# A change to a kernel

A Trainium2 kernel in raw Bass. Each change is traced through the code before it is run; then its result is given, and at the end why.

## The inputs

From the reference program:

~~~python
D_MODEL = 1024
BATCH = 1
SEQ = 256
DEPTH = 2
DEC_BATCH = 8
DEC_SEQ = 16
PAST_LEN = 128
CHUNK = 64
Q_BLOCK = 128
N_EVEN = (DEPTH + 1) // 2
N_ODD = DEPTH // 2
FOX_HEADS = 8
FOX_HD = 64
RET_HEADS = 4
RET_DK = 64
RET_DV = 128
ROPE_BASE = 10000.0
CONV_W = 31
CONV_CH = D_MODEL
N_GROUPS = 4
EXP_PER_GROUP = 8
TOP_K = 2
D_EXPERT = 256
EPS = 1e-6
FOX_W = FOX_HEADS * FOX_HD
RET_QK_W = RET_HEADS * RET_DK
RET_V_W = RET_HEADS * RET_DV
MIX_IN = 3 * FOX_W + FOX_HEADS + 2 * RET_QK_W + 2 * RET_V_W
MIX_OUT = FOX_W + RET_V_W
kernel_name = "hybrid_stream_encoder_step"
F32 = jnp.float32
_drawn_inputs = setup_inputs
def setup_inputs(seed: int = 0) -> dict:
    key = jax.random.key(seed)
    ks = list(jax.random.split(key, 32))
    def nrm(i, shape, scale):
        return scale * jax.random.normal(ks[i], shape, F32)
    return {
        'x_prompt': nrm(0, (BATCH, SEQ, D_MODEL), 1.0),
        'x_sample': nrm(1, (DEC_BATCH, DEC_SEQ, D_MODEL), 1.0),
        'cache_fox_k': nrm(2, (N_EVEN, DEC_BATCH, PAST_LEN, FOX_HEADS, FOX_HD), 1.0),
        'cache_fox_v': nrm(3, (N_EVEN, DEC_BATCH, PAST_LEN, FOX_HEADS, FOX_HD), 1.0),
        'cache_fox_logf': jax.nn.log_sigmoid(2.0 + nrm(4, (N_EVEN, DEC_BATCH, PAST_LEN, FOX_HEADS), 1.0)),
        'state_ret': nrm(5, (N_EVEN, DEC_BATCH, RET_HEADS, RET_DK, RET_DV), 0.5),
        'cache_conv': nrm(6, (N_ODD, DEC_BATCH, CONV_W - 1, CONV_CH), 0.5),
        'norm_mix': 1.0 + nrm(7, (DEPTH, D_MODEL), 0.02),
        'norm_ffn': 1.0 + nrm(8, (DEPTH, D_MODEL), 0.02),
        'w_in_mix': nrm(9, (N_EVEN, D_MODEL, MIX_IN), D_MODEL ** -0.5),
        'b_forget': 2.0 + nrm(10, (N_EVEN, FOX_HEADS), 0.5),
        'fox_q_gain': 1.0 + nrm(11, (N_EVEN, FOX_HD), 0.02),
        'fox_k_gain': 1.0 + nrm(12, (N_EVEN, FOX_HD), 0.02),
        'ret_gn_gain': 1.0 + nrm(13, (N_EVEN, RET_V_W), 0.02),
        'w_out_mix': nrm(14, (N_EVEN, MIX_OUT, D_MODEL), MIX_OUT ** -0.5),
        'w_pw1': nrm(15, (N_ODD, D_MODEL, 2 * CONV_CH), D_MODEL ** -0.5),
        'b_pw1': nrm(16, (N_ODD, 2 * CONV_CH), 0.02),
        'w_dw': nrm(17, (N_ODD, CONV_W, CONV_CH), CONV_W ** -0.5),
        'b_dw': nrm(18, (N_ODD, CONV_CH), 0.02),
        'conv_ln_g': 1.0 + nrm(19, (N_ODD, CONV_CH), 0.02),
        'conv_ln_b': nrm(20, (N_ODD, CONV_CH), 0.02),
        'w_pw2': nrm(21, (N_ODD, CONV_CH, D_MODEL), CONV_CH ** -0.5),
        'w_router_group': nrm(22, (DEPTH, D_MODEL, N_GROUPS), D_MODEL ** -0.5),
        'b_router_group': nrm(23, (DEPTH, N_GROUPS), 0.01),
        'w_router_expert': nrm(24, (DEPTH, D_MODEL, N_GROUPS * EXP_PER_GROUP), D_MODEL ** -0.5),
        'b_router_expert': nrm(25, (DEPTH, N_GROUPS * EXP_PER_GROUP), 0.01),
        'w_exp_gate': nrm(26, (DEPTH, N_GROUPS, EXP_PER_GROUP, D_MODEL, D_EXPERT), D_MODEL ** -0.5),
        'w_exp_up': nrm(27, (DEPTH, N_GROUPS, EXP_PER_GROUP, D_MODEL, D_EXPERT), D_MODEL ** -0.5),
        'w_exp_down': nrm(28, (DEPTH, N_GROUPS, EXP_PER_GROUP, D_EXPERT, D_MODEL), D_EXPERT ** -0.5),
    }
def setup_inputs(seed=0):
    import zlib
    import numpy as np
    out = dict(_drawn_inputs(seed))
    spreads = {}
    factors = {'fox_q_gain': 3.047, 'fox_k_gain': 3.114, 'conv_ln_b': 4.158}
    for name, (base, spread) in spreads.items():
        noise = np.random.default_rng([zlib.crc32(name.encode()), seed]).standard_normal(out[name].shape)
        drawn = base * np.exp(spread * noise) if base else spread * noise
        out[name] = __import__('jax').numpy.asarray(drawn.astype(out[name].dtype))
    for name, factor in factors.items():
        out[name] = (out[name] * factor).astype(out[name].dtype)
    return out
~~~

## The kernel

This version passes the check below. Parts that the changes do not touch are left out, as marked.

~~~python
import itertools
from contextlib import ExitStack
import numpy as np
import concourse.bass as bass
from concourse import mybir
F32 = mybir.dt.float32
F32R = mybir.dt.float32r
I32 = mybir.dt.int32
ALU = mybir.AluOpType
ACT = mybir.ActivationFunctionType
AXX = mybir.AxisListType.X
P = 128
D = 1024
KD = D // P
NT = 3
TOK = NT * P
SEQ, NS, LS, PAST = 256, 8, 16, 128
FH, FD = 8, 64
RH, RK, RV = 4, 64, 128
# ... lines 20 to 29 left out
NP = NE // 2
MAXWIN = TOK // CAP
EPS = 1e-6
STATE_STORES = 2
CONV_STORES = 2
NEG = -1e30
NBLK = TOK // LS
PBLK = SEQ // LS
STRIP = 32
NSTRIP = P // STRIP
ROUNDS = (3, 3, 2, 3, 2, 3, 3, 4)
PE_TAPS = [r * NSTRIP for r in ROUNDS]
UNIT = 2048
LO, HI, SLOTS = 6, 12, 18
RINGS = ((17, 6, 7, 8, 16, 9, 15, 14, 13, 12, 10, 11, 0, 1, 2, 3, 4, 5), (6, 7, 8, 9, 10, 11, 12, 13, 14, 15, 16, 17, 0, 1, 2, 3, 4, 5))
LOADS = 6 * NE // 2
HALF = LOADS // 2
NEEDED = [q for p in range(HALF // 6 - 1) for q in list(range(6 * p, 6 * p + 4)) + ([6 * p - 2, 6 * p - 1] if p else [])]
NEEDED += [HALF + n for n in (-8, -7, -6, -5, -4, -3, -2, -1)]
def place(q):
    return q % HALF % SLOTS
# ... lines 51 to 57 stand in the diff
DVE_MIXED = ("ff_abs", "lf_ready", "kd_ready", "qd_ready", "mixr_ready")
def gammas():
    return 1.0 - 2.0 ** (-5.0 - np.arange(RH, dtype=np.float64))
def layout(parts):
    at, n = {}, 0
    for name, width in parts:
        at[name] = (n, n + width)
        n += width
    return at, n
CONSTS, CONST_W = layout([
    ("ident", P), ("tri", P), ("strict", P), ("ones", P), ("blk", P), ("mask", 2 * P), ("smask", TOK), ("suffix", P), ("cos", NT * 32), ("sin", NT * 32), ("iota", 2 * CAP), ("wins", MAXWIN - 1), ("tie", EPG),
    ("onesd", P), ("eps", 1), ("strip", STRIP), ("tid", NT)])
RCONSTS, RCONST_W = layout([
    ("dec_p", RH * P), ("dec_s", RH * P), ("kdec_p", RH), ("kdec_s", 2 * RH), ("qdec_p", RH * P),
    ("qdec_s", RH * P)])
SMALL, SMALL_W = layout([("gains", 4 * KD), ("wr", 2 * KD * NR), ("br", 2 * NR), ("smt", 40), ("wdt", KD * CONV_W), ("gq", 1)])
MIXC, MIXC_W = layout([("clf", NS * FH), ("wf", KD * STRIP), ("gk", FD), ("bf", FH)])
ORDER = (6, 7, 8, 9, 0, 1, 2, 3, 4, 5, 10, 11)
ITEMS = 2 * FH
N_IN = MIX // UCOL
N_A = N_IN + 2 + 4
# ... lines 79 to 84 left out
def constants():
# ... lines 86 to 113 left out
    put("eps", np.full((P, 1), EPS))
    put("tid", np.stack([p + P * t - EMPTY for t in range(NT)], 1))
# ... lines 116 to 128 left out
    half = (p // RK)[:, None, None]
    putr("qdec_s", np.where(par[None, None, :] == half, np.stack([gg ** (idx + 1.0) for gg in g], 0)[None], 0.0))
# ... lines 131 to 152 left out
def build(nc, a, o):
    with ExitStack() as ctx:
        sems = {}
        def S(name):
            if name not in sems:
                sems[name] = ctx.enter_context(nc.semaphore(name))
            return sems[name]
# ... lines 160 to 169 left out
        X = keep("X", [P, NT, D])
# ... lines 171 to 187 left out
        C = {n: cst[:, x0:x1] for n, (x0, x1) in CONSTS.items()}
# ... lines 189 to 255 left out
        Y = under_m("Y", [P, 2, D])
# ... lines 257 to 269 left out
        IDX = rm("IDX", [P, NP, 2], I32)
# ... lines 271 to 274 left out
        YB = [[slot[at + t][:, :].rearrange("p (c n) -> p c n", c=2) for t in range(NT)] for at in (6, 6)]
# ... lines 276 to 293 left out
        PS = nc.alloc_psum_tensor("PS", [P, 8, 512], F32)
        experts = a["experts"]
        rows = [nc.dram_tensor(f"rows{lay}", [TOK, D], F32, kind="Internal").ap() for lay in range(2)]
        outs = [nc.dram_tensor(f"outs{lay}", [2 * TOK, D], F32, kind="Internal").ap() for lay in range(2)]
# ... lines 298 to 310 left out
        def _(sp):
# ... lines 312 to 314 left out
            for t in range(NT):
                sp.dma_start(X[:, t, :], a["x_tok"][:, t, :]).then_inc(S(f"tile_moved{t}"), 16)
# ... lines 317 to 319 left out
            for i in range(1, N_A):
# ... lines 321 to 325 left out
                elif i < N_IN + 2:
# ... lines 327 to 332 left out
            def expert_load(lay, q, half=0):
                sp.dma_start(slot[RINGS[lay][place(q)]][:, :], experts[bass.ds(half * HALF + (lay * LOADS + q), 1), :, :].rearrange("o p n -> p (o n)")).then_inc(
# ... lines 335 to 340 left out
            def outs_back(lay, u):
                sp.wait_ge(S("scattered"), u * SENT + SENT)
                for t in range(NT):
                    sp.dma_start(YB[lay][t], outs[lay].rearrange("(c t p) n -> t p c n", c=2, p=P)[t]).then_inc(
                        S(f"tile_moved{t}"), 16)
            def expert_loads(lay, extra0):
# ... lines 347 to 352 left out
                with sp.Fori(1, n * 2 + 2) as half:
                    for q in NEEDED:
                        freed(b + half * (NP // 2), q - SLOTS if q >= SLOTS else q + SLOTS * (laps(q) - 1) - HALF)
                        expert_load(lay, q, half % 2)
# ... lines 357 to 383 left out
            for i in range(12):
                if i < 4:
                    sp.wait_ge(S("gu_done"), b1 * 4 - 11 + i)
                elif i < LO:
# ... lines 388 to 397 left out
                if i == LO - 1:
# ... lines 399 to 402 left out
                    sp.wait_ge(S("x_done"), NT)
# ... lines 404 to 417 left out
            for t in range(NT):
                sp.wait_ge(S("x_done"), NT + t + 1)
                sp.dma_start(o["y"][:, t, :], X[:, t, :]).then_inc(S(f"tile_moved{t}"), 16)
# ... lines 421 to 423 left out
        def _(pool):
# ... lines 425 to 436 left out
            nc.gpsimd.memset(Z, 0.0).then_inc(S("pool_set"), 1)
            pool.wait_ge(S("pool_set"), 1)
            for lay in range(2):
                for t in range(2 * NT):
                    store(outs[lay][P * t:P * (t + 1), :], Z, "zeroed")
            dve_mixed(pool, "kd_ready")
            pool.wait_ge(S("ret_tr"), NT)
            nc.gpsimd.memset(QT[FD:FD + 1, :, :], 1.0).then_inc(S("pool_set"), 1)
# ... lines 445 to 451 left out
            pool.dma_start(KT[FD:FD + 1, :, :], CR[0:FH, :]).then_inc(S("kt_row"), 16)
            pool.wait_ge(S("y_done"), RH)
            pool.wait_ge(S("stored"), 16 * STATE_STORES)
            pool.dma_start(KTC[0:FD, :, :, :], a["k_past"]).then_inc(S("kc_in"), 16)
            pool.dma_start(KTC[FD:FD + 1, :, :, :].rearrange("o h b n -> o (h b) n"),
                           CT[0:NS * FH, :]).then_inc(S("kc_in"), 16)
            pool.wait_ge(S("k_ready"), NT)
            store(o["fox_k_prompt"][0].rearrange(tiles, p=P), pj(EVERY, slice(0, 2), KO, VO), "mix_stored")
            store(o["fox_k_sample"][0].rearrange(flat), pj(EVERY, 2, KO, VO), "mix_stored")
            pool.wait_ge(S("pj_ready"), 28)
            store(o["fox_v_prompt"][0].rearrange(tiles, p=P), pj(EVERY, slice(0, 2), VO, RQO), "mix_stored")
            pool.wait_ge(S("pj_ready"), 36)
            store(o["fox_v_sample"][0].rearrange(flat), pj(EVERY, 2, VO, RQO), "mix_stored")
            store(o["conv_kept"], a["cache_conv"][0, :, LS:HIST, :], "mix_stored")
            def reached(name, n):
                pool.wait_ge(S(name), n)
                pool.sem_inc(S("pool_step"), 1)
            def gather(lay, b, u, p):
                past(pool, "rows_tr", b * 2 + (2 * lay + (2 * (p - 1) if p >= 2 else 0)))
                reached("idx_read", u * UNITS + (lay + 1 + (p + 1 if p >= 2 else 0)))
# ... lines 472 to 481 stand in the diff
                    pool.wait_ge(S("x_mixed"), 2 * NT * lay + 2 * t + 2)
                    pool.dma_start(rows[lay][P * t:P * (t + 1), :], X[:, t, :]).then_inc(S("rows_in"), 16)
                pool.wait_ge(S("rows_in"), 16 * NT * (lay + 1))
                b0, u0 = layer_base(lay, extra0)
# ... lines 486 to 491 stand in the diff
                    b, u = b0 + w * NP, u0 + w
                    for p in range(NP):
                        if p < NP - 1:
# ... lines 495 to 502 stand in the diff
            store(o["conv_prompt"], U[:, :, PBLK - 1, LS:LS + HIST])
            pool.wait_ge(S("unew_ready"), KD)
            store(o["conv_new"], UN[:, :, :])
            moe(1, extra0)
            pool.wait_ge(S("stored"), 16 * (STATE_STORES + CONV_STORES))
            pool.wait_ge(S("mix_stored"), 16 * 7)
        @block.tensor
        def _(pe):
            mm = nc.tensor.matmul
            def full(seg, i):
                before = N_A // LO if seg == "c" else 0
                first = 1 if i % LO == 0 else 0
                pe.wait_ge(S(f"full{i % LO}"), 16 * (before + i // LO + 1 - first))
            pieces = iter(enumerate(PIECES))
            def in_bank(n):
                return (6, 7, 0, 1)[n] if n < 4 else 6 + n % 2
            def dense_in(m):
                for n, (pos, t) in itertools.islice(pieces, m):
                    w = dense(pos)
                    if t == 0 and n:
# ... lines 523 to 531 left out
            def filler(bank, times, tile, cols):
                for _ in range(times):
                    mm(PS[:, bank, 0:cols], tile[:, 0:P], tile[:, 0:cols], start=True, stop=True, skip_group_check=True)
# ... lines 535 to 538 left out
            for half in range(2):
                for j in range(4):
                    k = 4 * half + j
                    last = mm(PS[STRIP * j:STRIP * (j + 1), 5, 0:TOK], WF[:, k, :], HT[:, k, :], start=half == 0,
                              stop=half == 1, skip_group_check=True, tile_position=(0, STRIP * j))
# ... lines 544 to 559 left out
            def ret_scores(h):
# ... lines 561 to 568 left out
                for t in range(NT):
                    tt = slice(P * t, P * (t + 1))
                    last = mm(PS[:, h % 2, tt], QRT[0:RK, RH + h, tt], QRT[0:RK, h, tt], start=True, stop=True)
# ... lines 572 to 578 left out
            def ret_out(h):
# ... lines 580 to 589 left out
                bank = 4 + h % 2
                mm(PS[:, bank, 0:P], SD[:, h % 2, 0:P], v[0], start=True, stop=True)
                mm(PS[:, bank, P:2 * P], SD[:, h % 2, P:2 * P], v[1], start=True, stop=False)
                mm(PS[:, bank, P:2 * P], QD1[0:RK, h, :], S1[0:RK, h, 0, :], start=False, stop=True)
                out = PS[:, bank, 2 * P:3 * P]
# ... lines 595 to 716 left out
            def fox_mixed_transposes(t):
# ... lines 718 to 720 left out
                elif t == 1:
# ... lines 722 to 724 left out
                bank = 7 if t < 2 else 2
                for k in range(4):
                    last = nc.tensor.transpose(PS[:, bank, P * k:P * (k + 1)], pj(EVERY, t, QO + P * k, QO + P * (k + 1)), ident)
                last.then_inc(S("mf_tr"), 1)
            def ret_projected(n):
# ... lines 730 to 732 left out
                elif n in (2, 3):
                    pe.wait_ge(S("r_added"), n)
                elif n == 4:
                    pe.wait_ge(S("mf_ready"), 2)
                elif n == 5:
# ... lines 738 to 746 left out
            def out_half(seg, first, lhs, lay, t, h, parts=None):
# ... lines 748 to 750 left out
                elif lay == 0 and i < 2:
                    pe.wait_ge(S("r_added"), 5 + i)
                elif lay == 0:
# ... lines 754 to 773 left out
            pe.wait_ge(S("pool_set"), 2)
            scores(0)
            for i in range(ITEMS + 1):
# ... lines 777 to 786 left out
                elif i == 7:
                    ret_mixed_transposes(0)
                elif i == 8:
                    ret_mixed_transposes(1)
                    ret_mixed_transposes(2)
                elif i == 9:
                    ret_projected(0)
                elif i == 10:
                    ret_projected(1)
                elif i in (11, 12):
                    fox_mixed_transposes(i - 11)
                    ret_projected(i - 9)
                elif i in (13, 14):
                    ret_projected(i - 9)
                elif i >= 15:
                    fox_projected(0, i - 15)
            def project_out(lay, half):
                def token_transposes(t, h):
                    pe.wait_ge(S("x_mixed"), 2 * NT * lay + 2 * t + h + 1)
                    pe.wait_ge(S("hm_dve" if h else "hm_act"), NT * lay + t)
                    for k in range(4 * h, 4 * h + 4):
                        last = nc.tensor.transpose(PS[:, 4 + h, P * (k % 4):P * (k % 4 + 1)], X[:, t, P * k:P * (k + 1)], ident)
# ... lines 809 to 825 left out
                if lay:
                    half(0, 0)
                    half(0, 1)
                half(1, 0)
# ... lines 830 to 833 left out
                half(1, 1)
# ... lines 835 to 841 left out
                half(2, 0)
# ... lines 843 to 845 left out
                half(2, 1)
# ... lines 847 to 852 left out
            def moe(lay, extra0):
                def first_rows(ts):
                    for k in range(KD):
                        for t in ts:
                            last = mm(PS[:, k // 4, P * (k % 4):P * (k % 4 + 1)], X[:, t, P * k:P * (k + 1)],
# ... lines 858 to 869 left out
                def looked_up(b, u, p, unit, cols):
# ... lines 871 to 875 left out
                    elif unit == 0:
                        pe.wait_ge(S("gates_ready"), lay + 1)
                    elif unit == NP:
                        pe.wait_ge(S("gt_ready"), u + 1)
                    past(pe, "idx_read", u * UNITS + (lay + (1 + max(unit - 1, 0) if unit >= 0 else 0)))
                    for t in range(NT):
                        for e in range(2):
                            last = mm(PS[CAP * e:CAP * (e + 1), 6 + unit % 2, 0:n], G[:, p % 2, 2 * t + e, :],
                                      TB[:, t, 2 * (p % NP) + e, cols], start=t == 0, stop=t == NT - 1, skip_group_check=True)
                    last.then_inc(S("idx_done"), 1)
                def rows_transposed(b, u, p):
                    pe.wait_ge(S("xg_ready"), b * 2 + (2 * lay + 2 * p))
                    if p % 2:
                        pe.wait_ge(S("gathered1"), u * (8 * NP) + 16 * (lay + p // 2 + 1))
                    else:
                        pe.wait_ge(S("gathered0"), u * (8 * NP) + 16 * (p // 2))
                    for k in range(KD):
                        last = nc.tensor.transpose(PS[:, k // 4, P * (k % 4):P * (k % 4 + 1)], XGT[:, p % 2, P * k:P * (k + 1)],
                                                   ident)
                        if k % 4 == 3:
                            last.then_inc(S("rows_tr"), 1)
                def full_unit(u, q):
                    n = laps(q)
                    pe.wait_ge(S(f"ex_full{place(q)}"),
                               u * (16 * 2 * n) + 16 * (n * (q // HALF) + q % HALF // SLOTS + 1))
# ... lines 901 to 908 stand in the diff
                            pe.wait_ge(S("xg_ready"), b * 2 + (2 * lay + 2 * p + k // 4 + 1))
                        if k % 2 == 0:
                            full_unit(u, q)
                        w = slot[RINGS[lay][place(q)]][:, :].rearrange("p (k e n) -> p k e n", k=2, e=2)
                        for e in range(2):
                            last = mm(PS[CAP * e:CAP * (e + 1), 2 + p % 2, :], XG[:, p % 2, k, CAP * e:CAP * (e + 1)],
                                      w[:, k % 2, e, :], start=k == 0, stop=k == KD - 1, skip_group_check=True)
                        if k % 2:
                            last.then_inc(S("gu_done"), 1)
                def hidden_transposed(b, p):
                    pe.wait_ge(S("hid_ready"), b + (p + 1))
                    for j in range(2):
                        last = nc.tensor.transpose(PS[:, 2 + p % 2, P * j:P * (j + 1)], HT2[:, p % 2, P * j:P * (j + 1)],
                                                   ident)
                    last.then_inc(S("hid_tr"), 1)
                def down(b, u, p):
                    pe.wait_ge(S("hidT_ready"), b + (p + 1))
                    if p:
                        pe.wait_ge(S("y_ready"), b + p)
                    for j in range(2):
                        q = 6 * p + 4 + j
                        full_unit(u, q)
                        w = slot[RINGS[lay][place(q)]][:, :].rearrange("p (e n) -> p e n", e=2)
                        for n in range(2):
                            for e in range(2):
                                last = mm(PS[CAP * e:CAP * (e + 1), 4 + n, :], HID[:, p % 2, j, e, :],
                                          w[:, e, 512 * n:512 * (n + 1)], start=j == 0, stop=j == 1,
                                          skip_group_check=True)
                    last.then_inc(S("d_done"), 1)
                comb_bank = (6, 2, 4)
                def slots_transposed(u):
                    pe.wait_ge(S("idx_read"), u * UNITS + (lay + NP))
                    for t in range(NT):
                        last = nc.tensor.transpose(PS[:, 6, P * t:P * (t + 1)],
# ... lines 943 to 950 stand in the diff
                               start=True, stop=True).then_inc(S("comb_done"), 1)
                def x_transposes(ts, ks):
                    for k in ks:
                        for t in ts:
                            last = nc.tensor.transpose(PS[:, k, P * t:P * (t + 1)], X[:, t, P * k:P * (k + 1)], ident)
                        if 2 in ts:
# ... lines 957 to 967 stand in the diff
                looked_up(b0, u0, 1, -1, slice(1, 3))
                pe.wait_ge(S("steps_known"), lay + 1)
                n = pe.value_load(NW[0:1, lay:lay + 1], min_val=0, max_val=MAXWIN - 1)
                with pe.Fori(0, n + 1) as w:
                    b, u = b0 + w * NP, u0 + w
                    for p in range(NP):
                        if p == NP - 1:
                            down(b, u, p - 1)
                        gate_up(b, u, p, 0)
                        if p == 0:
                            looked_up(b, u, 0, 0, slice(0, 4))
                            looked_up(b, u, 1, 1, slice(0, 4, 3))
                        gate_up(b, u, p, 1)
                        if p + 1 < NP:
                            rows_transposed(b, u, p + 1)
                        looked_up(b, u, p + 2, p + 2, slice(0, 4) if p + 2 < NP else slice(1, 3))
                        if p == NP - 3:
                            slots_transposed(u)
                        if 1 <= p < NP - 1:
                            down(b, u, p - 1)
# ... lines 988 to 994 stand in the diff
                pe.wait_ge(S("gathered1"), (u0 + n) * (8 * NP) + (8 * NP + 16 * (lay + 1)))
                if lay == 0:
                    x_transposed(NT)
                return n
            extra0 = moe(0, 0)
            pe.wait_ge(S("dn_ready"), 1)
            for t in range(NT):
                last = mm(PS[:, t, TOK:TOK + P], C["ones"], DN[:, t, :], start=True, stop=True)
            last.then_inc(S("rb_done"), 1)
            def glu_half(c, g):
                m, cc = divmod(c, 2)
                if cc == 0:
                    full("c", 2 * m + g)
                if c >= 2 and g == 0:
                    pe.wait_ge(S("u_ready"), c - 1)
                w = dense(2 * m + g)
                for k in range(KD):
                    if c == g == 0:
                        pe.wait_ge(S("hc_ready"), k + 1)
                    last = mm(PS[:, 2 * (c % 2) + g, 0:TOK], w[:, k, P * cc:P * (cc + 1)], HC[:, k, :],
# ... lines 1015 to 1017 left out
            def taps(c):
# ... lines 1019 to 1022 left out
                elif c:
# ... lines 1024 to 1076 left out
        def _(act):
            q = InOrder(act, S("act_step"))
            A = nc.scalar.activation
            def preload(func):
                q.settle()
                q.link(A(stat[:, 13:14], C["eps"], func))
            def square(n, t, dst):
                q.do(A(dst, X[:, t, :], ACT.Square, accum_out=norms[:, n, t:t + 1]))
            def rms(n, t0, t1):
                q.settle()
                q.link(A(norms[:, n, 3 + t0:3 + t1], norms[:, n, t0:t1], ACT.Sqrt, scale=1.0 / D,
                         bias=C["eps"] if n else stat[:, 14:15]), S("rms_ready"))
# ... lines 1089 to 1145 left out
            q.link(A(SM[:, 0:12], SM[:, 0:12], ACT.Sqrt, scale=1.0 / RV, bias=C["eps"]), S("act_mixed"))
# ... lines 1147 to 1152 left out
            q.link(A(stat[:, 12:13], C["eps"], ACT.Copy), S("act_mixed"))
            evacuate(2)
            act.wait_ge(S("qk_sumsq"), 1)
            q.link(A(MS[:, :], MS[:, :], ACT.Sqrt, scale=1.0 / FD, bias=C["eps"]), S("qk_rms"))
# ... lines 1157 to 1164 left out
            q.link(A(MS[:, :], MS[:, :], ACT.Sqrt, scale=1.0 / FD, bias=C["eps"]), S("qk_rms"))
# ... lines 1166 to 1184 left out
            def fox_mixed(t):
                act.wait_ge(S("mf_tr"), t + 1)
                bank = 7 if t < 2 else 2
                q.do(A(HT[:, 0:4, P * t:P * (t + 1)], PS[:, bank, :].rearrange("p (k n) -> p k n", n=P), ACT.Copy),
# ... lines 1189 to 1213 left out
            def moe(lay, extra0):
# ... lines 1215 to 1228 left out
                act.wait_ge(S("rstd_ready"), (NT + 1) * (lay + 1))
                q.do(A(TB[:, :, :, 2], bc(norms[:, gain, 6:9], 2, NE), ACT.Copy))
                q.settle()
                q.link(A(stat[:, 12:13], C["eps"], ACT.Copy), S("tb_ready"))
                preload(ACT.Exp)
                act.wait_ge(S("gl_centred"), 2 * lay + 1)
                q.link(A(E4[:, :, :], E4[:, :, :], ACT.Exp), S("gl_exp"))
                act.wait_ge(S("gl_centred"), 2 * lay + 2)
                q.link(A(R8[:, 21:24], R8[:, 18:21], ACT.Exp), S("gl_exp"))
                preload(ACT.Silu)
                def silu(b, u, p):
                    act.wait_ge(S("gu_done"), b * 4 + (4 * p + 4))
                    act.wait_ge(S("idx_read"), u * UNITS + (lay + 2 + p))
                    if p:
                        act.wait_ge(S("hid_ready"), b + p)
                    A(SG[:, :], PS[:, 2 + p % 2, 0:FE], ACT.Silu, scale=SC[:, p, 0:1]).then_inc(S("silu_ready"), 1)
                def hidden_out(b, p):
                    act.wait_ge(S("hid_tr"), b + (p + 1))
                    A(HID[:, p % 2, :, :, :].rearrange("p j e n -> p (j e n)"), PS[:, 2 + p % 2, 0:FE], ACT.Copy
                      ).then_inc(S("hidT_ready"), 1)
# ... lines 1249 to 1256 stand in the diff
                act.wait_ge(S("steps_known"), lay + 1)
                n = act.value_load(NW[0:1, lay:lay + 1], min_val=0, max_val=MAXWIN - 1)
                with act.Fori(0, n + 1) as w:
                    b, u = b0 + w * NP, u0 + w
                    for p in range(NP):
                        if p == NP - 1:
                            y_out(b, u, p - 1)
                        silu(b, u, p)
                        if 1 <= p < NP - 1:
                            y_out(b, u, p - 1)
                        hidden_out(b, p)
                    y_out(b, u, NP - 1)
                    act.wait_ge(S("scattered"), u * SENT + SENT)
                return n
            extra0 = moe(0, 0)
            preload(ACT.Sqrt)
            for t in range(NT):
                act.wait_ge(S("x_done"), t + 1)
                square(2, t, SQC[:, t, :])
            rms(2, 0, NT)
# ... lines 1277 to 1289 left out
            for c in range(KD):
# ... lines 1291 to 1294 left out
                q.link(A(stat[:, 12:13], C["eps"], ACT.Copy), S("uhist_ready"))
# ... lines 1296 to 1302 left out
                for half in range(2):
                    q.do(A(RS[:, c % 2, 2 * half:2 * half + 2, :], PS[:, 4 + 2 * half:6 + 2 * half, 0:TOK], ACT.Copy))
                q.settle()
                q.link(A(stat[:, 12:13], C["eps"], ACT.Copy), S("strips_out"))
                if c + 2 == KD:
                    sigmoids(c + 1)
                elif c + 2 < KD:
# ... lines 1310 to 1318 left out
            for cols in (slice(0, P), slice(P, TOK)):
                q.do(A(VR[:, cols], PS[:, 1, cols], ACT.Sqrt, bias=C["eps"]), S("cstd_ready"))
# ... lines 1321 to 1330 left out
        def _(dve):
            q = InOrder(dve, S("dve_step"))
            V = nc.vector
            def tt(out, in0, in1, op, sem=None):
                q.link(V.tensor_tensor(out, in0, in1, op), sem)
# ... lines 1336 to 1353 left out
            for lay in range(2):
                tt(WR[:, lay, :, :], WR[:, lay, :, :], bc(GC[:, 2 * lay + 1, :], 2, NR), ALU.mult, S("wr_ready"))
# ... lines 1356 to 1358 left out
            tt(FF[:, :, :], FF[:, :, :], bc(BF[:, :], 1, NT), ALU.add)
# ... lines 1360 to 1363 left out
            def rotate(t):
# ... lines 1365 to 1372 left out
                q.link(V.tensor_tensor(RT[:, t, :, RK // 2:RK], T1[:, t], T2[:, t], ALU.add))
# ... lines 1374 to 1378 left out
            tt(LF[:, :, :], FF[:, :, :], LT[:, :, :], ALU.subtract, S("dve_mixed"))
            dve.wait_ge(S("ret_in"), 16)
            for t in range(2):
                tt(KDP[:, t], RT[:, t, RH:2 * RH, :], bc(RC["kdec_p"], 2, RK), ALU.mult)
            for par in range(2):
                tt(KDS[:, :, par, :], RT[:, 2, RH:2 * RH, :],
# ... lines 1385 to 1391 left out
            tt(QD1[0:RK], QRT[0:RK, 0:RH, P:2 * P], RC["qdec_p"][0:RK].rearrange("p (h n) -> p h n", h=RH), ALU.mult)
            act_mixed(dve, "qd2_in")
            tt(QD2[:, :, :], QD2[:, :, :], RC["qdec_s"].rearrange("p (h n) -> p h n", h=RH), ALU.mult, S("dve_mixed"))
            gam = gammas()
            def decay(h):
# ... lines 1397 to 1406 left out
                q.link(V.scalar_tensor_tensor(S1[0:RK, h, 1, :], S1[0:RK, h, 0, :], float(gam[h] ** P),
                                              PS[0:RK, 2 + h % 2, P:2 * P], ALU.mult, ALU.add), S("s2_ready"))
            def centre(h):
# ... lines 1410 to 1412 left out
                tt(YR[:, :, h, :], YR[:, :, h, :], bc(mean, 2, RV), ALU.subtract, S("yr_centred"))
# ... lines 1414 to 1421 left out
            for j in range(4):
                for h in range(RH):
                    q.do(V.scalar_tensor_tensor(STN[:, j, h, :], STt[:, j, h, :], float(gam[h] ** LS),
                                                PS[:, j, RV * h:RV * (h + 1)], ALU.mult, ALU.add),
# ... lines 1426 to 1429 left out
            for t in range(NT):
                tt(YR[:, t, :, :], YR[:, t, :, :], bc(SM[:, RH * t:RH * (t + 1)], 2, RV), ALU.mult)
            def head_norms(c0, i):
                for t in range(NT):
                    dve.wait_ge(S("pj_ready"), 16 + 6 * i + t)
                    src, sq = pj(EVERY, t, c0, c0 + FH * FD), pj(EVERY, t, RGO, MIX)
                    tt(sq, src, src, ALU.mult)
                    red(MS[:, FH * t:FH * (t + 1)], sq.rearrange("p (h d) -> p h d", d=FD), ALU.add,
# ... lines 1438 to 1440 left out
                for t in range(NT):
                    v = pj(EVERY, t, c0, c0 + FH * FD).rearrange("p (h d) -> p h d", d=FD)
                    tt(v, v, bc(MS[:, FH * t:FH * (t + 1)], 2, FD), ALU.mult, None if i else S("q_ready"))
                    if i:
                        tt(v, v, bc(GK[:, :], 1, FH), ALU.mult, S("k_ready"))
            head_norms(QO, 0)
            for t in range(NT):
# ... lines 1448 to 1450 left out
                if t == 0:
                    dve.wait_ge(S("gn_in"), 16)
                    tt(pj(EVERY, EVERY, RQO, RVO), pj(EVERY, EVERY, RQO, RVO), bc(GN[:, :], 1, NT), ALU.mult)
# ... lines 1454 to 1459 left out
            def mask(i):
# ... lines 1461 to 1464 left out
                if i < FH:
                    q.do(V.scalar_tensor_tensor(SS[:, i % 2, 0:P], PS[:, i % 2, 0:P], CQ[:, 0, h:h + 1],
                                                C["mask"][:, P:2 * P], ALU.add, ALU.add))
                    q.link(V.scalar_tensor_tensor(SS[:, i % 2, P:3 * P], PS[:, i % 2, P:3 * P], CQ[:, 1, h:h + 1],
                                                  C["mask"], ALU.add, ALU.add))
# ... lines 1470 to 1472 left out
                else:
                    q.link(V.scalar_tensor_tensor(SS[:, i % 2, :], PS[:, i % 2, 0:TOK], CQ[:, 2, h:h + 1], C["smask"],
                                                  ALU.add, ALU.add))
# ... lines 1476 to 1490 left out
            def add_ret(n):
                t, h = divmod(n, 2)
                dve.wait_ge(S("ret_done"), n + 1)
                v = X[:, t, 512 * h:512 * (h + 1)]
                q.link(V.tensor_tensor(v, v, PS[:, RET_BANK[n], :], ALU.add), S("r_added"))
            def add_half(lay, i):
                t, h = divmod(i, 2)
                dve.wait_ge(S("out_done"), 2 * NT * lay + i + 1)
                v = X[:, t, 512 * h:512 * (h + 1)]
                q.do(V.tensor_tensor(v, v, PS[:, RING[i % 4], :], ALU.add), S("x_mixed"))
            act_mixed(dve, "csum_read")
            mask(0)
            for i in range(ITEMS + 1):
# ... lines 1504 to 1507 left out
                if i == 6:
                    act_mixed(dve, "rg_silu")
                    tt(pj(EVERY, EVERY, RGO, MIX), pj(EVERY, EVERY, RGO, MIX), pj(EVERY, EVERY, RQO, RVO), ALU.mult, S("dve_mixed"))
                elif 9 <= i < 15:
# ... lines 1512 to 1519 left out
            def logits_out(lay, t):
                gain = 2 * lay + 1
                dve.wait_ge(S("logits_done"), NT * lay + t + 1)
                q.do(V.scalar_tensor_tensor(LG[:, t, :], PS[:, 2 + t % 2, 0:NR], norms[:, gain, 6 + t:7 + t],
                                            BR[:, lay, :], ALU.mult, ALU.add), S("lg_ready"))
            def of_tiles(name, t0, t1):
                return R8[:, name + t0:name + t1]
            def group_chosen(t0, t1):
# ... lines 1528 to 1538 left out
                for t in ts_:
                    q.do(V.scalar_tensor_tensor(SE[:, t, :].rearrange("p (g e) -> p g e", g=NG),
                                                bc(FAR[:, t, :], 2, EPG), NEG,
                                                LG[:, t, NG:NR].rearrange("p (g e) -> p g e", g=NG), ALU.add, ALU.add))
                q.settle()
            def first_max(onehot, best, t0, t1):
# ... lines 1545 to 1551 left out
                tt(onehot[:, t0:t1, :], onehot[:, t0:t1, :], bc(of_tiles(3, t0, t1), 2, NE), ALU.is_equal)
            def second_chosen(t0, t1):
                q.link(V.scalar_tensor_tensor(SE[:, t0:t1, :], O1[:, t0:t1, :], 2 * NEG, SE[:, t0:t1, :], ALU.mult, ALU.add))
                first_max(O2, 15, t0, t1)
                tt(SE[:, t0:t1, :], O1[:, t0:t1, :], O2[:, t0:t1, :], ALU.add, S("chosen"))
            def steps_of(lay, t0, t1):
                dve.wait_ge(S("ranks_done"), 2 * lay + (1 if t0 == 0 else 2))
                q.link(V.scalar_tensor_tensor(SL[:, t0:t1, :], PS[:, 7, NE * t0:NE * t1].rearrange("p (t n) -> p t n", n=NE),
                                              1.0, SE[:, t0:t1, :], ALU.add, ALU.mult))
                q.link(V.tensor_scalar(SV[:, :, :].rearrange("p q (t e) -> p q t e", e=2)[:, :, t0:t1, :],
                                       SL[:, t0:t1, :].rearrange("p t (q e) -> p q t e", e=2), -1.0, None, ALU.add))
# ... lines 1563 to 1567 left out
            def add_projection(lay):
# ... lines 1569 to 1596 left out
                q.link(V.scalar_tensor_tensor(TB[:, :, :, 0], O2[:, :, :], float(TOK), bc(C["tid"], 2, NE), ALU.mult, ALU.add),
                       S("code_ready"))
                first_onehots(1, 0, 3, S("g_ready"))
                tt(E4[:, :, :], LG[:, :, 0:NG], bc(R8[:, 0:3], 2, NG), ALU.subtract, S("gl_centred"))
                tt(R8[:, 18:21], R8[:, 15:18], R8[:, 12:15], ALU.subtract, S("gl_centred"))
            add_projection(0)
            def moe(lay, extra0):
                gain = 2 * lay + 1
                def onehot(u, p):
                    dve.wait_ge(S("idx_done"), u * UNITS + (lay + p))
                    V.tensor_tensor(G[:, p % 2, :, :], bc(ranks_of(p), 1, NT * 2), bc(SV[:, p % NP, :], 2, CAP),
                                    ALU.is_equal).then_inc(S("g_ready"), 1)
                def index_out(u, p, unit, kinds, cols):
                    dve.wait_ge(S("idx_done"), u * UNITS + (lay + unit + 2))
                    n = len(range(2)[cols])
                    V.tensor_scalar(IDX[:, p % NP, kinds], PS[:, 6 + unit % 2, 0:n], float(EMPTY), None, ALU.add)
                    V.tensor_copy(SC[:, p % NP, cols], PS[:, 6 + unit % 2, n:2 * n]).then_inc(S("idx_read"), 1)
# ... lines 1614 to 1623 left out
                        dve.wait_ge(S("rows_tr"), b * 2 + (2 * lay + 2 * p + h + 1))
                        V.tensor_tensor(XG[:, p % 2, 4 * h:4 * h + 4, :], PS[:, h, :].rearrange("p (k n) -> p k n", n=P),
                                        bc(GC[:, gain, 4 * h:4 * h + 4], 2, P), ALU.mult).then_inc(S("xg_ready"), 1)
                def gates():
                    dve.wait_ge(S("gl_exp"), 2 * lay + 1)
                    red(R8[:, 6:9], E4[:, :, :], ALU.add)
                    q.link(V.reciprocal(R8[:, 9:12], R8[:, 6:9]))
                    dve.wait_ge(S("gl_exp"), 2 * lay + 2)
                    ts(R8[:, 24:27], R8[:, 21:24], 1.0, None, ALU.add)
                    q.link(V.reciprocal(R8[:, 24:27], R8[:, 24:27]))
                    tt(R8[:, 27:30], R8[:, 24:27], R8[:, 9:12], ALU.mult)
                    tt(R8[:, 30:33], R8[:, 27:30], R8[:, 21:24], ALU.mult)
                    tt(O1[:, :, :], O1[:, :, :], bc(R8[:, 27:30], 2, NE), ALU.mult)
                    tt(O2[:, :, :], O2[:, :, :], bc(R8[:, 30:33], 2, NE), ALU.mult)
                    tt(TB[:, :, :, 3], O1[:, :, :], O2[:, :, :], ALU.add, S("gates_ready"))
                def extra_windows():
                    dve.wait_ge(S("counts_done"), lay + 1)
                    q.link(V.tensor_reduce(out=R8[:, 33:34], in_=PS[:, 5, 0:NE], axis=AXX, op=ALU.max))
                    ts(R8[:, 34:39], C["wins"], R8[:, 33:34], None, ALU.is_lt)
                    red(R8[:, 39:40], R8[:, 34:39], ALU.add)
                    ts(NW[:, lay:lay + 1], R8[:, 39:40], 1.0, None, ALU.mult, sem=S("steps_known"))
# ... lines 1645 to 1651 stand in the diff
                with dve.Fori(0, n + 1) as w:
                    b, u = b0 + w * NP, u0 + w
                    index_out(u, 0, 0, slice(0, 2), slice(0, 2))
                    index_out(u, 1, 1, slice(0, 1), slice(1, 2))
                    onehot(u, 2)
                    for p in range(NP):
                        hidden(b, p)
                        if p + 1 < NP:
                            rows_out(b, p + 1)
                        if p + 2 < NP:
                            index_out(u, p + 2, p + 2, slice(0, 2), slice(0, 2))
                        else:
                            index_out(u, p + 2, p + 2, slice(1, 2), slice(0, 1))
                        if p == NP - 3:
                            dve.wait_ge(S("gt_tr"), u + 1)
                            V.tensor_copy(GT[:, :], PS[:, 6, 0:TOK]).then_inc(S("gt_ready"), 1)
                            V.tensor_scalar(SV[:, :, :], SV[:, :, :], float(-CAP), None, ALU.add).then_inc(S("sv_moved"), 1)
                            dve.wait_ge(S("sv_moved"), u + 1)
# ... lines 1670 to 1686 stand in the diff
            for t in range(NT):
                q.do(V.tensor_scalar(DN[:, t, :], ident, norms[:, 2, 6 + t:7 + t], None, ALU.mult),
                     S("dn_ready") if t == NT - 1 else None)
            q.do(V.memset(U[:, :, 0, 0:HIST], 0.0))
            q.link(V.memset(U[:, :, 1, 0:HIST - LS], 0.0))
            dve.wait_ge(S("rb_ready"), 1)
            for k in range(KD):
                dve.wait_ge(S("tr_done"), k + 1)
                q.do(V.scalar_tensor_tensor(HC[:, k, :], PS[:, k, 0:TOK], GC[:, 2, k:k + 1], RB[:, :], ALU.mult,
                                            ALU.mult), S("hc_ready"))
            def blocks(x):
                return x.rearrange("p (b l) -> p b l", l=LS)
            def gated(c):
                dve.wait_ge(S("sig_ready"), c + 1)
                q.do(V.scalar_tensor_tensor(U[:, c, :, HIST:], blocks(PS[:, 2 * (c % 2), 0:TOK]), SMT[:, c:c + 1],
                                            blocks(SGC[:, c % 2, :]), ALU.add, ALU.mult), S("u_ready"))
            def diagonals(c):
                if c >= 2:
                    dve.wait_ge(S("taps_done"), c - 1)
                q.do(V.tensor_tensor(DG[:, c % 2, 0:PE_TAPS[c], :], bc(C["strip"], 1, PE_TAPS[c]),
                                     bc(WDT[:, c, 0:PE_TAPS[c]], 2, STRIP), ALU.mult), S("diag_ready"))
            def folded(c):
# ... lines 1709 to 1714 left out
                q.do(V.tensor_tensor(YC[:, c, :], YC[:, c, :], part, ALU.add), S("y_conv"))
            diagonals(0)
            for c in range(KD):
# ... lines 1718 to 1724 left out
                for w in range(PE_TAPS[c], CONV_W):
# ... lines 1726 to 1732 left out
                    if n == 0:
                        ins = V.tensor_scalar(acc, src, tap, SMT[:, 16 + c:17 + c], ALU.mult, ALU.add)
                    elif n == 1:
                        ins = V.tensor_scalar(acc, src, tap, None, ALU.mult)
                    else:
                        ins = V.scalar_tensor_tensor(acc, src, tap, acc, ALU.mult, ALU.add)
                    q.do(ins, side)
                q.settle()
                q.link(V.tensor_tensor(YC[:, c, :], YC[:, c, :], YD[:, :], ALU.add), S("conv_sum"))
# ... lines 1742 to 1817 left out
~~~

## The check

Each version is built for the chip and then run in the instruction-level simulator with its race detector on. The run must end, and the outputs must be finite and agree with the reference within bounds. A version can fail by a data race, a semaphore race, a deadlock, NaN or inf, wrong values, a read of memory that it has not written, or a refusal by the build. The simulator fills memory that was never written with NaN and refuses most reads of bytes that still belong to an earlier tile.

## Change 1, to the kernel above

~~~diff
--- before.py
+++ after.py
@@ -51,7 +51,7 @@
 def laps(q):
     return len(range(place(q), HALF, SLOTS))
 UNITS = NP + 2
-SENT = 16 * (NP - 1)
+SENT = 16 * NP
 EMPTY = 1024
 UCOL = 256
 ACT_MIXED = ("ft_ready", "ff_in", "ff_ln", "qd2_in", "yr_rms", "csum_read", "rg_silu")
@@ -472,10 +472,12 @@
                 pool.indirect_dma_start(XGT[:, p % 2, :], None, rows[lay], bass.IndirectOffsetOnAxis(IDX[:, p % NP, 1:2], 0),
                                         bounds_check=TOK - 1, oob_is_err=False).then_inc(S(f"gathered{p % 2}"), 16)
             def scatter(lay, b, u, p):
-                if p:
-                    pool.wait_ge(S("scattered"), u * SENT + 16 * p)
+                pool.wait_ge(S("scattered"), u * SENT + 16 * (p + 1))
                 reached("y_ready", b + (p + 1))
                 pool.indirect_dma_start(outs[lay], bass.IndirectOffsetOnAxis(IDX[:, p, 0:1], 0), Y[:, p % 2, :], None,
+                                        bounds_check=2 * TOK - 1, oob_is_err=False).then_inc(S("scattered"), 16)
+            def scatter_last(lay):
+                pool.indirect_dma_start(outs[lay], bass.IndirectOffsetOnAxis(IDX[:, NP - 1, 0:1], 0), Y[:, 1, :], None,
                                         bounds_check=2 * TOK - 1, oob_is_err=False).then_inc(S("scattered"), 16)
             def moe(lay, extra0):
                 for t in range(NT):
@@ -486,6 +488,8 @@
                 if lay == 0:
                     pool.wait_ge(S("zeroed"), 16 * 4 * NT)
                 gather(lay, b0, u0, 1)
+                nc.gpsimd.memset(Y[:, 1, :], 0.0).then_inc(S("pool_set"), 1)
+                pool.wait_ge(S("pool_set"), 3 + lay)
                 pool.wait_ge(S("steps_known"), lay + 1)
                 n = pool.value_load(NW[0:1, lay:lay + 1], min_val=0, max_val=MAXWIN - 1)
                 with pool.Fori(0, n + 1) as w:
@@ -495,8 +499,11 @@
                             gather(lay, b, u, p + 2)
                         if p >= 1:
                             scatter(lay, b, u, p - 1)
+                        else:
+                            scatter_last(lay)
                         if p == NP - 1:
                             gather(lay, b, u, p + 2)
+                    reached("y_ready", b + NP)
                 return n
             extra0 = moe(0, 0)
             pool.wait_ge(S("uhist_ready"), KD)
@@ -901,8 +908,6 @@
                 def gate_up(b, u, p, half):
                     if p >= 2 and half == 0:
                         pe.wait_ge(S("hidT_ready"), b + (p - 1))
-                    elif p == 0 and half == 0:
-                        pe.wait_ge(S("comb_added"), u * (2 * NT) + (lay + 1))
                     for k in range(4 * half, 4 * half + 4):
                         q = 6 * p + k // 2
                         if k % 4 == 0:
@@ -943,8 +948,8 @@
                                                    G[:, 1, 2 * t:2 * t + 2, :].rearrange("p e c -> p (e c)"), ident)
                     last.then_inc(S("gt_tr"), 1)
                 def combined(b, u):
-                    pe.wait_ge(S("y_ready"), b + NP)
-                    pe.wait_ge(S("idx_read"), u * UNITS + (lay + 1 + UNITS))
+                    pe.wait_ge(S("y_ready"), b)
+                    pe.wait_ge(S("idx_read"), u * UNITS + (lay + 1))
                     for t in range(NT):
                         for h in range(2):
                             mm(PS[:, comb_bank[t] + h, :], GT[:, P * t:P * (t + 1)], Y[:, 1, 512 * h:512 * (h + 1)],
@@ -957,11 +962,15 @@
                             last.then_inc(S("tr_done"), 1)
                 def x_transposed(after):
                     pe.wait_ge(S("x_done"), after)
-                    if after < NT:
-                        x_transposes((after - 1,), range(6))
+                    if after == 1:
+                        x_transposes((0,), (0, 1, 6, 7))
+                    elif after == 2:
+                        x_transposes((1,), (0, 1, 6, 7))
+                        x_transposes((0, 1), (2, 3))
                     else:
-                        x_transposes((2,), range(6))
-                        x_transposes((0, 1, 2), (6, 7))
+                        x_transposes((2,), range(4))
+                        x_transposes((0, 1, 2), (4, 5))
+                        x_transposes((2,), (6, 7))
                 b0, u0 = layer_base(lay, extra0)
                 pe.wait_ge(S("g_ready"), b0 + (2 * lay + 1))
                 first_rows((2,))
@@ -988,7 +997,7 @@
                         hidden_transposed(b, p)
                     down(b, u, NP - 1)
                     rows_transposed(b, u, NP)
-                    combined(b, u)
+                combined(b0 + (n * NP + NP), u0 + (n + 1))
                 if lay == 0:
                     x_transposed(1)
                     x_transposed(2)
@@ -1249,8 +1258,8 @@
                 def y_out(b, u, p):
                     act.wait_ge(S("d_done"), b + (p + 1))
                     act.wait_ge(S("idx_read"), u * UNITS + (lay + 2 + p))
-                    if p >= 2:
-                        act.wait_ge(S("scattered"), u * SENT + 16 * (p - 1))
+                    if p:
+                        act.wait_ge(S("scattered"), u * SENT + 16 * p)
                     A(Y[:, p % 2, :], PS[:, 4:6, :].rearrange("p a n -> p (a n)"), ACT.Copy,
                       scale=SC[:, p, 1:2]).then_inc(S("y_ready"), 1)
                 b0, u0 = layer_base(lay, extra0)
@@ -1645,7 +1654,7 @@
                 b0, u0 = layer_base(lay, extra0)
                 extra_windows()
                 rows_out(b0, 0)
-                dve.sem_inc(S("comb_added"), 1)
+                V.tensor_scalar(IDX[:, NP - 1, 0:1], C["eps"], 0.0, float(EMPTY), ALU.mult, ALU.add)
                 index_out(u0, 1, -1, slice(1, 2), slice(0, 1))
                 gates()
                 n = dve.value_load(NW[0:1, lay:lay + 1], min_val=0, max_val=MAXWIN - 1)
@@ -1670,17 +1679,20 @@
                         if p + 1 < NP:
                             onehot(u, p + 3)
                     rows_out(b, NP)
-                    dve.wait_ge(S("comb_added"), u * (2 * NT) + (lay + 1))
-                    for t in range(NT):
-                        for h in range(2):
-                            dve.wait_ge(S("comb_done"), u * (2 * NT) + (2 * t + h + 1))
-                            v = X[:, t, 512 * h:512 * (h + 1)]
-                            V.tensor_tensor(v, v, PS[:, (6, 2, 4)[t] + h, :], ALU.add).then_inc(S("comb_added"), 1)
-                dve.wait_ge(S("comb_added"), (u0 + n) * (2 * NT) + (lay + 1 + 2 * NT))
-                for t in range(NT):
+                def add_back(t):
                     dve.wait_ge(S(f"tile_moved{t}"), 16 * (lay + 2))
                     for c in range(2):
-                        tt(X[:, t, :], X[:, t, :], YB[lay][t][:, c, :], ALU.add, S("x_done") if c else None)
+                        tt(X[:, t, :], X[:, t, :], YB[lay][t][:, c, :], ALU.add)
+                def add_last(t):
+                    dve.wait_ge(S("comb_done"), 2 * NT * lay + 2 * t + 2)
+                    bank, v = (6, 2, 4)[t], X[:, t, :].rearrange("p (h n) -> p h n", h=2)
+                    tt(v, v, PS[:, bank:bank + 2, :], ALU.add, S("x_done"))
+                add_back(0)
+                add_back(1)
+                add_last(0)
+                add_last(1)
+                add_back(2)
+                add_last(2)
                 return n
             extra0 = moe(0, 0)
             rstd(2, 0, NT, NT + 2)
~~~

### Trace

**Step 1. The hunks.**
- `SENT` goes from 16·(NP−1) to 16·NP. It scales every `scattered` target.
- Pool `scatter` always waits `16 * (p + 1)`. The new `scatter_last` sends `Y[:, 1, :]` through `IDX[:, NP - 1, 0:1]`.
- Pool `moe` gains a memset of `Y[:, 1, :]` with `pool_set`, calls `scatter_last` at p = 0, and ends each window on `reached("y_ready", b + NP)`.
- PE `gate_up` loses its `comb_added` wait.
- `combined` moves after the loop with new targets. `x_transposed` gets a new bank order.
- ACT `y_out` waits `scattered` from p = 1.
- DVE writes `IDX[:, NP - 1, 0:1]` in place of `sem_inc(comb_added)`. The in-window adds go, and `add_back`/`add_last` follow the loop.

**Step 2. Counts on `scattered`.** RINGS and LOADS fit NE = 32, NP = 16, SENT = 256. A window has `scatter_last` at p = 0 and `scatter` 0 to 14, which is 16 DMAs or 256. `scatter(0)` waits 256u+16, which is `scatter_last`. `scatter(14)` waits 256u+240, which is `scatter(13)`. `outs_back` and ACT wait 256u+256, met by `scatter(14)`. The totals agree.

**Step 3. Can two increments meet one wait?** `scatter_last` has no `scattered` wait, and ACT's wait at 256(u+1) could be still open. Pool first passes `gather(2)` of window u+1, whose `reached("idx_read", ... p + 1)` with p = 2 needs lay+4, the index of unit 2. DVE issues that `index_out` after `hidden(b, 0)`, whose body is left out. If that waits on `silu_ready`, as its place implies, it needs `silu(b, 0)` of window u+1, which ACT issues after `act.wait_ge(S("scattered"), u * SENT + SENT)`. The old count is thus complete before `scatter_last` issues. This order rests on one unseen wait, but that wait is needed by the data flow itself.

**Step 4. The Y halves.** `y_out(1)` writes `Y[:, 1]` and waits 256u+16, the old last pair sent. `y_out(2)` waits 256u+32, which is `scatter(0)`. `y_out(15)` waits 256u+240, `scatter(13)`, the previous user of half 1. `y_out(0)` has no wait of its own, but ACT's window-end wait covers `scatter(14)`. `scatter_last` of the next window follows `reached("y_ready", b + NP)`, so it reads finished data.

**Step 5. IDX of the last pair.** In window u+1 the old `IDX[:, 15, 0:1]` is read at p = 0. DVE rewrites it at p = 13. By then ACT has passed `y_out(1)`, since `hidden(13)` depends on `silu(13)`, issued after `y_out(11)`. `y_out(1)` waited for `scatter_last` complete, so the rewrite comes later.

In the first window the value is eps·0 + 1024 = 1024, above the bound 767, with `oob_is_err=False`, so nothing lands and the semaphore still rises. The write carries no increment, but DVE's later `idx_read` increments come from instructions behind it; the Trainium skill gives VectorE strict FIFO order, with the next op held until the pipe drains. Pool needs lay+4 of them first. The operands are a [P,1] fp32 input in SBUF, an int32 output and two immediates, which is legal.

**Step 6. The memset.** Without it the first `scatter_last` would read bytes that `Y` has not written. `pool_set` has printed increments 1 (Z) and 2 (QT), so the waits for 3 and 4 name the new ones, provided lines 445 to 451 add none. Layer 1's memset follows `x_mixed` of layer 1, well after layer 0's `combined`.

Does `Y` lie over something still read? `under_m` is left out. Pool stands behind all `x_mixed`, `rows_in` and `idx_read` lay+1, hence behind the mixing work on PE and DVE. Stores counted by `mix_stored` and `stored` are only awaited at the printed end. Whether they share bytes with half 1 cannot be settled, nor whether the router tiles used by `gates()` do; IDX comes from `rm`, another allocator. This stays open.

**Step 7. What `comb_added` guarded on PE.** `gate_up(0)` writes bank 2. In the first window it waits `xg_ready`, raised in `rows_out(b0, 0)`, after DVE's reads of logits in banks 2 and 3. Later, bank 2 was last read by `hidden_out(14)`, seen by `down(14)` through `hidT_ready`. Bank 3 is covered likewise by `down(15)`. Banks 6 and 7: `looked_up` units 0 and 1 wait `idx_read` u·18+lay+1, all units of the earlier windows.

Banks 4 and 5: `down(0)` has no `y_ready` wait, and `combined` no longer supplies one. `down(0)` waits `hidT_ready` b+1, from `hidden_out(b, 0)`, which ACT issues after `y_out(15)` of the earlier window. ScalarE is strict FIFO, so the read is over.

**Step 8. `combined` after the loop.** With n = 0, `y_ready` target is b0+16, the last `y_out`. `idx_read` target is (u0+1)·18+lay+1, every unit including 16 and 17 in banks 6 and 7. Banks 2 and 3 are free after `hidden_out(15)`, 4 and 5 after `y_out(15)`. `GT` is the last window's copy; PE saw `gt_ready` at unit NP. With n = 2 the arguments are b0+48 and u0+3, also right. No last pair is counted twice: windows before the last go out by `scatter_last`, the last one by matmul only, and its rows in `outs` remain zero from Z.

**Step 9. The adds and transposes.** `comb_done` rises 6 per layer; `add_last(t)` waits 6·lay+2t+2, both halves. It has one PSUM input of shape [P,2,512], matching `v`, as the PSUM page's one-PSUM-input rule asks. `x_done` rises once per tile, in the order 0, 1, 2, so SP's NT and NT+t+1 hold. `tile_moved` at lay 0 is 32, at lay 1 is 48.

At `x_done` 1, PE writes banks 0, 1, 6, 7: 6 and 7 were read by `add_last(0)`, and 0 and 1 by `rows_out(b, NP)`, earlier on DVE. At 2, banks 2 and 3 were read by `add_last(1)`. At 3, banks 4 and 5 by `add_last(2)`. All tiles reach all eight banks: 0, 1, 6, 7 get tiles 0, 1, 2 separately; 2 and 3 get 0 and 1, then 2; 4 and 5 get all. `tr_done` rises in the order k = 0 to 7, matching DVE's k+1.

**Step 10. Cycles.** `y_out(1)` waits for `scatter_last`, which needs unit 2 and hence `hidden(0)`, neither behind `y_out(1)`. `scatter(0)` needs only `y_ready` b+1. The window-end `reached` needs `y_out(15)`, which needs `scatter(13)`, already issued. No cycle appears.

**Step 11. Weighing.** No printed line shows a fault. The riskiest new access is the early memset of `Y[:, 1, :]`: its later writers are closed by `y_out`'s `scattered` wait, its earlier owners only by `x_mixed` and `idx_read`, with the layout unseen. A data race there is the leading alternative. The forecast is a pass.

Verdict before the run: it passes the check (chance of passing: 77 in 100).

### Result

The version passed the check. It also gave the right result on a Trainium2 chip.

## Why change 1 passed

A near version failed with a data race:

~~~text
PsumBankConflict: PSUM bank conflict (core 0): DVE READ(PS) and the earlier PE WRITE(PS) both use PSUM bank 2, partitions 0-31, and nothing orders them: the earlier instruction is PE instruction #1555 and engine DVE is only synchronized with PE instructions through #1550.
Prior Instruction I-4534 :  PE Matmult out=[dt.float32@PS_set+1024:[[4096, 128], [1, 128]]] in=[dt.float32@cst_50_set:[[1905, 128], [1, 128]], dt.float32@X_49_set+256:[[3072, 128], [1, 128]]] start_tensor_calc=True stop_tensor_calc=True is_transpose=True tile_size=(128, 128) tile_position=(0, 0) 
[cut]
~~~

From that version to this one:

~~~diff
--- before.py
+++ after.py
@@ -963,9 +963,13 @@
                 def x_transposed(after):
                     pe.wait_ge(S("x_done"), after)
-                    if after < NT:
-                        x_transposes((after - 1,), range(6))
+                    if after == 1:
+                        x_transposes((0,), (0, 1, 6, 7))
+                    elif after == 2:
+                        x_transposes((1,), (0, 1, 6, 7))
+                        x_transposes((0, 1), (2, 3))
                     else:
-                        x_transposes((2,), range(6))
-                        x_transposes((0, 1, 2), (6, 7))
+                        x_transposes((2,), range(4))
+                        x_transposes((0, 1, 2), (4, 5))
+                        x_transposes((2,), (6, 7))
                 b0, u0 = layer_base(lay, extra0)
                 pe.wait_ge(S("g_ready"), b0 + (2 * lay + 1))
~~~

The most delicate place is PE reusing PSUM banks in `x_transposed` while DVE is still reading `combined`'s results. `comb_bank` puts tile 0 in banks 6 and 7, tile 1 in 2 and 3, tile 2 in 4 and 5, and each `add_last(t)` raises `x_done` only after reading its own pair.

The near version ran `x_transposes((after - 1,), range(6))` at `x_done` 1. The message's PE transpose writes `PS_set+1024`, with 512 fp32 per bank: bank 2, first 128 columns. Its source `X_49_set+256` is tile 0, k = 2. The DVE READ is likely `add_last(1)`; the message names no DVE instruction. DVE is ordered with PE only through #1550, and the transpose is #1555.

Here `x_transposes((0,), (0, 1, 6, 7))` touches only 6 and 7, just read, and 0 and 1, read by `rows_out(b, NP)`, which stands ahead of the adds on DVE. Banks 2 and 3 wait for `x_done` 2, banks 4 and 5 for 3. The deciding rule, that two engines on one bank and quadrant must be ordered, comes from the message and the PSUM page.

The trace in hindsight. Step 9 decided it: it paired each bank with its last DVE reader and `x_done` value. Steps 2 to 4 recount correctly (16 sends, `SENT` 256), as do step 8's b0+16 and b0+48.

Step 5 is false in "with the next op held until the pipe drains": the VectorE page says an unheld next op starts earlier and that the drain is no visibility fence. The run found no race there.

Step 6 is false in "only awaited at the printed end": Pool's `pool.wait_ge(S("stored"), 16 * STATE_STORES)` stands before the `KTC` loads, so an early part of `stored` is awaited long before the memset. Step 10 is false in "needs only `y_ready` b+1": `scatter(0)` also waits `scattered` 256u+16, as step 2 says, and stands behind `gather(3)` on Pool. Neither needs `y_out(2)`, so the printed waits still show no cycle there.

Step 3 rested on the left-out `hidden`, step 7 on the unseen `past`, and step 6 left the former owners of `Y` and lines 445 to 451 open; the pass shows no fault in these on the paths that the simulator's run took, and the chip gave the right result in its run.

To carry over. When PSUM reads move later and a following PE stage reuses those banks, list for each bank its last reader on each engine and the semaphore value that this reader, or a later compute instruction or drain on its engine, raises, and check that each PE write waits for such a value, directly or through another engine's wait for it.
